# A change to a kernel

A Trainium2 kernel in Tile. Each change is traced through the code before it is run; then its result is given, and at the end why.

## The inputs

From the reference program:

~~~python
D_MODEL = 1024
BATCH = 1
SEQ = 1024
DEPTH = 1
RET_HEADS = 4
RET_DK = 128
RET_DV = 256
RET_CHUNK = 128
SWA_HEADS = 8
SWA_KV_HEADS = 2
SWA_DH = 64
WINDOW = 128
D_FF = 4 * D_MODEL
EPS = 1e-6
RET_QK = RET_HEADS * RET_DK
RET_V = RET_HEADS * RET_DV
SWA_Q = SWA_HEADS * SWA_DH
SWA_KV = SWA_KV_HEADS * SWA_DH
IN_SPLITS = (RET_QK, RET_QK, RET_V, RET_V, SWA_Q, SWA_KV, SWA_KV, D_MODEL, D_MODEL)
D_IN = sum(IN_SPLITS)
SPLIT_IDX = tuple(int(i) for i in np.cumsum(IN_SPLITS)[:-1])
MIX_WIDTH = D_MODEL
POOL_WIDTH = MIX_WIDTH // 2
POOL_WINDOWS = (2, 4, 8, 16)
N_POOL_GROUPS = len(POOL_WINDOWS)
POOL_GROUP_WIDTH = POOL_WIDTH // N_POOL_GROUPS
ATTN_WIDTH = MIX_WIDTH - POOL_WIDTH
HEAD_DIM = 64
N_HEADS = ATTN_WIDTH // HEAD_DIM
IN_WIDTH = POOL_WIDTH + 3 * ATTN_WIDTH + N_HEADS
D_FF_2 = 4 * D_MODEL
BLOCK_Q = 128
LN_EPS = 1e-5
NEG_INF = -1e30
ALPHA = float((2.0 * DEPTH) ** 0.25)
BETA = float((8.0 * DEPTH) ** -0.25)
_drawn_inputs = setup_inputs
def setup_inputs(seed=0):
    out = dict(first_inputs(seed))
    for name, value in second_inputs(seed + 1).items():
        if name != "x":
            out[name + "_2"] = value
    return out
def setup_inputs(seed=0):
    import zlib
    import numpy as np
    out = dict(_drawn_inputs(seed))
    spreads = {}
    factors = {'post_mix_norm': 3.557,
     'pre_mlp_norm': 4.133,
     'post_mlp_norm': 4.521,
     'b_f_2': 4.328,
     'pool_scale_2': 3.191,
     'ln2_b_2': 2.667}
    for name, (base, spread) in spreads.items():
        noise = np.random.default_rng([zlib.crc32(name.encode()), seed]).standard_normal(out[name].shape)
        drawn = base * np.exp(spread * noise) if base else spread * noise
        out[name] = __import__('jax').numpy.asarray(drawn.astype(out[name].dtype))
    for name, factor in factors.items():
        out[name] = (out[name] * factor).astype(out[name].dtype)
    return out
~~~

## The kernel

This version passes the check below. Parts that the changes do not touch are left out, as marked.

~~~python
from contextlib import ExitStack
import numpy as np
import concourse.bass as bass
import concourse.tile as tile
from concourse import mybir
from concourse._compat import with_exitstack
F32 = mybir.dt.float32
R32 = mybir.dt.float32r
BF16 = mybir.dt.bfloat16
AF = mybir.ActivationFunctionType
ALU = mybir.AluOpType
T = 1024
D = 1024
EPS = 1e-6
LN_EPS = 1e-5
ALPHA = float(2.0 ** 0.25)
# ... lines 17 to 20 left out
BIG = 3.0e38
class Act:
    def __init__(self, pool, nk, tag, name):
        self.pool, self.nk, self.tag, self.name = pool, nk, tag, name
        self.t = {}
    def tile(self, part, th, kp):
        key = (part, th, kp)
        if key not in self.t:
            self.t[key] = self.pool.tile(
                [128, 2, 512], R32, tag=self.tag, name=f"{self.name}{part}{th}{kp}")
        return self.t[key]
    def rhs(self, part, k, th):
        return self.tile(part, th, k // 2)[:, k % 2, :]
    def lhs(self, part, k, t):
        return self.tile(part, t // 4, k // 2)[:, k % 2, (t % 4) * 128:(t % 4 + 1) * 128]
@with_exitstack
def body(ctx, tc, I, out, cfg):
    nc = tc.nc
    pool = lambda name, **kw: ctx.enter_context(tc.tile_pool(name=name, **kw))
    cp = pool("const", bufs=1)
    sp = pool("sb", bufs=1)
    pp = pool("ps", bufs=1, space=bass.MemoryType.PSUM)
    dp = pool("dr", bufs=1, space=bass.MemoryType.DRAM)
    B = cfg
    def big(tag, dt=F32, name="big", shape=(128, 1024)):
        return sp.tile(list(shape), dt, tag=tag, name=name, bufs=B[tag])
    def half(tag="e", dt=F32, name="half", shape=(128, 512)):
        return sp.tile(list(shape), dt, tag=tag, name=name, bufs=B[tag])
    def small(w=8, name="small"):
        return sp.tile([128, w], F32, tag="s", name=name, bufs=B["s"])
    def psum(tag, shape=(128, 512)):
        return pp.tile(list(shape), F32, tag=tag, name="ps_" + tag, bufs=B["ps" + tag])
    act = nc.scalar.activation
    tt = nc.vector.tensor_tensor
    stt = nc.vector.scalar_tensor_tensor
    ptt = nc.gpsimd.tensor_tensor
    dma = nc.sync.dma_start
    def copy(out, in_, scale=1.0):
        act(out, in_, AF.Copy, scale=scale)
    def load(src, n=1024, name="raw", tag="raw"):
        t = sp.tile([128, 1040 if tag == "raw" else 1024], F32, tag=tag, name=name, bufs=B[tag])
        dma(out=t[:, :n], in_=src)
        return t
    def split(dst_h, dst_l, src):
        copy(dst_h, src)
        tt(dst_l, src, dst_h.bitcast(F32), ALU.subtract)
    def weights(src, n=1024, tag="w"):
        raw = load(src, n)
        wd = 1040 if tag == "w" else 1024
        h = sp.tile([128, wd], R32, tag=tag, name="wh", bufs=B[tag])
        l = sp.tile([128, wd], R32, tag=tag, name="wl", bufs=B[tag])
# ... lines 72 to 101 stand in the diff
    upper = cp.tile([128, 128], F32, name="upper")
    vec = cp.tile([128, 128], F32, name="vec")
    junk = cp.tile([128, 512], BF16, name="junk")
    dma(out=vec, in_=I["vec"])
    NV = {}
    o = 0
    for nm, w in VEC:
        NV[nm] = vec[:, o:o + w]
        o += w
    mhalf = NV["mhalf"]
    hT = Act(sp, 8, "a", "hT")
    hT.pool = type("P", (), {"tile": lambda self, s, d, tag, name: sp.tile(s, d, tag=tag, name=name, bufs=B[tag])})()
# ... lines 114 to 122 stand in the diff
                g = NV["g_pre"][:, k:k + 1]
# ... lines 124 to 150 stand in the diff
    def ths(th):
        return slice(th * 512, (th + 1) * 512)
    def stack_q(dst):
        def ev(th, ps, scaled=True):
            q = half("e", name="q32")
            H = half("e", R32, name="qH")
            L = half("e", R32, name="qL")
            if scaled:
                tt(q, ps, Rbc[:, ths(th)], ALU.mult)
            else:
                copy(q, ps)
            split(H, L, q)
            for i in range(2):
                s = slice(i * 64, (i + 1) * 64)
                dma(out=dst[i][0:64, ths(th)].bitcast(F32), in_=H[s].bitcast(F32))
                dma(out=dst[i][64:128, ths(th)].bitcast(F32), in_=L[s].bitcast(F32))
        return ev
    def stack_k(dst_h, dst_l):
        def ev(th, ps, scaled=True):
            q = half("e", name="k32")
            H = half("e", R32, name="kH")
            L = half("e", R32, name="kL")
            if scaled:
                tt(q, ps, Rbc[:, ths(th)], ALU.mult)
            else:
                copy(q, ps)
            split(H, L, q)
            for i in range(2):
                s = slice(i * 64, (i + 1) * 64)
                for o in (0, 64):
# ... lines 181 to 239 stand in the diff
    ms_d = [dp.tile([128, T], F32, name=f"ms{m}") for m in range(8)]
    def gate(src, m, dst):
        def ev(th, ps):
# ... lines 243 to 256 stand in the diff
    nc.vector.tensor_scalar(nsink, NV["sinks"], -1.0, None, ALU.mult)
    wA = I["w_in_a"]
    kh = [big("a", R32, "kh") for _ in range(2)]
    kl = [big("a", R32, "kl") for _ in range(2)]
    VVs = [big("a", R32, "VV", (128, 8, 128)) for _ in range(2)]
    ev_k = stack_k(kh, kl)
# ... lines 263 to 266 left out
    def ev_v(th, ps):
        v = half("e", name="v32")
        tt(v, ps, Rbc[:, ths(th)], ALU.mult)
        pt = psum("x", (128, 4, 128))
        for j in range(4):
            nc.tensor.transpose(pt[:, j, :], v[:, j * 128:(j + 1) * 128], ident)
        for g in range(2):
            V = VVs[g][:, 4 * th:4 * th + 4, :]
            split(V[:, :, 0:64], V[:, :, 64:128], pt[:, :, g * 64:(g + 1) * 64])
    for th in range(2):
        unit_half(wk, hT, th, 8, 0, ev_k)
        unit_half(wv, hT, th, 8, 0, ev_v)
    def q_units(g):
        qs = [big("a", R32, "qs") for _ in range(4)]
# ... lines 281 to 297 stand in the diff
        z = load(zs_d[m], name="zs", tag="t")
        act(z[:, :1024], z[:, :1024], AF.Sigmoid)
        def ev(th, ps):
            y = half("e", name="ys")
            tt(y, ps, z[:, ths(th)], ALU.mult)
            dma(out=ms_d[m][:, ths(th)], in_=y)
        for th in range(2):
# ... lines 305 to 327 stand in the diff
            pt = psum("x", (128, 4, 128))
            ps = psum("x", (128, 4, 128))
            for j in range(4):
                c = slice((4 * gq + j) * 128, (4 * gq + j + 1) * 128)
                nc.tensor.transpose(pt[:, j, :], kT[:, c], ident)
            for j in range(4):
                c = slice((4 * gq + j) * 128, (4 * gq + j + 1) * 128)
                nc.tensor.matmul(ps[:, j, :], lhsT=kT[:, c], rhs=qT[:, c], start=True, stop=True)
            kd.append(half("pt", name="kd", shape=(128, 4, 128)))
            copy(kd[-1], pt, scale=NV["ret_kd"][:, h:h + 1])
# ... lines 338 to 354 stand in the diff
                else:
                    nc.vector.tensor_copy(s2, kv)
                s = s2
            st = small(8, "bn")
            mv = small(8, "mv")
            nc.vector.bn_stats(st[:, 0:6], o)
            nc.vector.bn_aggr(mv[:, 0:2], st[:, 0:6])
            tt(mv[:, 2:3], mv[:, 1:2], NV["ret_eps"][:, h:h + 1], ALU.add)
            rsqrt(mv[:, 3:4], mv[:, 2:3])
# ... lines 364 to 379 stand in the diff
        act(z[:, :1024], z[:, :1024], AF.Sigmoid)
        ys = load(ms_d[m], name="ysl", tag="t")
        def ev(th, ps):
            y = half("e", name="yr")
            tt(y, ps, z[:, ths(th)], ALU.mult)
            ptt(y, y, ys[:, ths(th)], ALU.add)
            split(mT.rhs(0, m, th), mT.rhs(1, m, th), y)
        unit_a(I["w_ret_out"][m], retT, ev)
    def out_rows(wsrc):
        return [weights(wsrc[k * 128:(k + 1) * 128, :], tag="t" if k < 3 else "a") for k in range(8)]
    def natural(a, ws, t, ks):
        res = []
        for hf in range(2):
            ps = psum("m")
            mm3(ps, [([a.lhs(0, k, t), a.lhs(1, k, t)], [p[:, ths(hf)] for p in w])
                     for k, w in zip(ks, ws)])
            res.append(ps)
        return res
# ... lines 398 to 403 left out
    def to_act(a, t, halves_of):
        th, o = t // 4, (t % 4) * 128
        for kp in range(4):
            pt = psum("x", (128, 2, 256))
            for kk in range(2):
                for j in range(2):
                    k = 2 * kp + kk
                    nc.tensor.transpose(pt[:, kk, j * 128:(j + 1) * 128],
                                        halves_of[j][k // 4][:, (k % 4) * 128:(k % 4 + 1) * 128], ident)
            split(a.tile(0, th, kp)[:, :, o:o + 256], a.tile(1, th, kp)[:, :, o:o + 256], pt)
    def gain(name):
        t = big("gain", name=name)
        dma(out=t, in_=I[name].partition_broadcast(128))
        return t
    x1_d = [dp.tile([128, D], F32, name=f"x1{t}") for t in range(8)]
    x2_d = [dp.tile([128, D], F32, name=f"x2{t}") for t in range(8)]
    ws = out_rows(I["w_out"])
    g1, g2 = gain("post_mix_norm"), gain("pre_mlp_norm")
    h2T = new_act(8, "h2T")
# ... lines 423 to 436 stand in the diff
        rs = mean_rsqrt(q, EPS)
# ... lines 438 to 447 stand in the diff
            def ev_of(k):
                def ev(th, ps):
                    rl = half("e", name="relu")
                    act(rl, ps, AF.Relu)
                    H, L = uT.rhs(0, k, th), uT.rhs(1, k, th)
                    act(H, rl, AF.Square)
# ... lines 454 to 456 left out
            if g == 0:
                wu = [weights(w_up[k]) for k in range(3)]
                for th in range(2):
                    for k in range(3):
                        unit_half(wu[k], a, th, 8, 0, ev_of(k))
                unit_a(w_up[3], a, ev_of(3))
            else:
                for k in range(4):
                    unit_a(w_up[4 * g + k], a, ev_of(k))
# ... lines 466 to 471 stand in the diff
                    for hf in range(2):
                        tt(acc[t][:, ths(hf)], ps[hf], acc[t][:, ths(hf)], ALU.add)
                if g == 7:
                    final(t, acc[t])
    def first1(t, ps):
        acc = big("a", name="acc")
        for hf in range(2):
            copy(acc[:, ths(hf)], ps[hf])
        return acc
    x2T = new_act(8, "x2T")
    pend = []
# ... lines 483 to 500 stand in the diff
        def ev(t, ps):
# ... lines 502 to 508 stand in the diff
        bp = half("h", name="lsb", shape=(128, 4, 64))
        y, mn, s, z = (ap[:, i, :] for i in range(4))
        q, pre = bp[:, 0, :], bp[:, 1, :]
        f = F.rearrange("p t h -> p (t h)")
        stt(y, f, -1.0, f, ALU.mult, ALU.max)
        act(y, y, AF.Exp, scale=-1.0)
# ... lines 515 to 527 left out
        ones = half("e", name="ones2", shape=(128, 128))
        nc.vector.memset(ones, 1.0)
        ps = psum("x")
        nc.tensor.matmul(ps[:, :64], lhsT=upper, rhs=mn, start=True, stop=False)
        nc.tensor.matmul(ps[:, :64], lhsT=ones, rhs=pre, start=False, stop=True)
        copy(y, ps[:, :64], scale=-8.0)
        ps2 = psum("x")
        nc.tensor.transpose(ps2[:64, :128], y, ident)
        row = half("h", name="crow_sb", shape=(128, 128))
# ... lines 537 to 552 stand in the diff
        split(pw[:, 0, :], pw[:, 1, :], raw[:, :128])
        u = big("t", name="u")
        unit_a(wA2[8 + g], x2T, lambda th, ps: copy(u[:, ths(th)], ps))
        win = 2 << g
        src = u
        for i in range(g + 1):
# ... lines 559 to 568 stand in the diff
            split(H, L, src[:, ths(th)])
            ps = psum("m")
            mm3(ps, [([pw[:, i, :] for i in range(2)], [H, L])])
# ... lines 572 to 657 stand in the diff
            nc.vector.bn_stats(st[:, 6 * hf:6 * hf + 6], zs[hf])
        mv = small(8, "lmv")
        nc.vector.bn_aggr(mv[:, 0:2], st[:, 0:12].rearrange("p (c s) -> p c s", s=6))
        nc.vector.tensor_scalar(mv[:, 2:3], mv[:, 1:2], LN_EPS, None, ALU.add)
        rsqrt(mv[:, 3:4], mv[:, 2:3])
        for hf in range(2):
            z = zs[hf]
# ... lines 665 to 690 stand in the diff
        for hf in range(2):
            stt(acc[:, ths(hf)], xr[:, ths(hf)], ALPHA, ps[hf], ALU.mult, ALU.add)
        return acc
    gb = []
    def final2(t, acc):
        if t == 0:
            gb.append(gain("ln2_g_2"))
            gb.append(gain("ln2_b_2"))
# ... lines 699 to 704 stand in the diff
def _pack_a(w):
    K, N = w.shape
    return np.ascontiguousarray(
        w.reshape(K // 128, 128, N // 128, 128).transpose(2, 1, 0, 3).reshape(N // 128, 128, K))
def _pack_b(w):
# ... lines 710 to 751 left out
    vg = []
# ... lines 753 to 792 left out
    I = {n: nc.dram_tensor(f"in_{n}_dram", a.shape, F32, kind="ExternalInput").ap() for n, a in arrays.items()}
# ... lines 794 to 803 left out
~~~

## The check

Each version is built for the chip and then run in the instruction-level simulator with its race detector on. The run must end, and the outputs must be finite and agree with the reference within bounds. A version can fail by a data race, a semaphore race, a deadlock, NaN or inf, wrong values, a read of memory that it has not written, or a refusal by the build. The simulator fills memory that was never written with NaN and refuses most reads of bytes that still belong to an earlier tile. Tile gives a tile its slot at its first write; tiles of one tag take their slots in the order in which the code first writes them, while other ready work may be reordered; a deadlock over slots is found when the kernel is built.

## Change 1, to the kernel above

~~~diff
--- before.py
+++ after.py
@@ -72,30 +72,60 @@
         split(h[:, :n], l[:, :n], raw[:, :n])
         return h, l
     PASSES = ((0, 0), (0, 1), (1, 0))
-    def mm3(ps, terms):
+    def mm3_steps(ps, terms):
         n = 3 * len(terms)
         i = 0
         for L, R in terms:
             for a, b in PASSES:
                 nc.tensor.matmul(ps, lhsT=L[a], rhs=R[b], start=i == 0, stop=i == n - 1)
                 i += 1
-    def unit_half(w, a, th, nk, off, evict):
+            yield 3
+    def run(steps):
+        for _ in steps:
+            pass
+    def mm3(ps, terms):
+        run(mm3_steps(ps, terms))
+    def half_steps(w, a, th, nk, off, evict):
         ps = psum("m")
-        mm3(ps, [([p[:, off + k * 128:off + (k + 1) * 128] for p in w],
-                  [a.rhs(0, k, th), a.rhs(1, k, th)]) for k in range(nk)])
+        yield from mm3_steps(ps, [([p[:, off + k * 128:off + (k + 1) * 128] for p in w],
+                                   [a.rhs(0, k, th), a.rhs(1, k, th)]) for k in range(nk)])
         evict(th, ps)
-    def unit_a(src, a, evict, nk=8):
+    def unit_half(*args):
+        run(half_steps(*args))
+    def a_steps(src, a, evict, nk=8):
         w = weights(src, nk * 128)
         for th in range(2):
-            unit_half(w, a, th, nk, 0, evict)
-    def unit_b(srcs, a, evict, n):
+            yield from half_steps(w, a, th, nk, 0, evict)
+    def unit_a(*args):
+        run(a_steps(*args))
+    def b_steps(srcs, a, evict, n):
         ws = [weights(s, 4 * n) for s in srcs]
         for t in range(8):
             ps = psum("m")
-            mm3(ps[:, :n], [([a.lhs(0, k, t), a.lhs(1, k, t)],
-                             [p[:, (k % 4) * n:(k % 4 + 1) * n] for p in ws[k // 4]])
-                            for k in range(8)])
+            yield from mm3_steps(ps[:, :n], [([a.lhs(0, k, t), a.lhs(1, k, t)],
+                                              [p[:, (k % 4) * n:(k % 4 + 1) * n] for p in ws[k // 4]])
+                                             for k in range(8)])
             evict(t, ps)
+    def unit_b(*args):
+        run(b_steps(*args))
+    class Filler:
+        def __init__(self):
+            self.q = []
+            self.credit = 0.0
+        def add(self, *steps):
+            self.q.extend(steps)
+        def __call__(self, n):
+            self.credit += n
+            while self.credit > 0 and self.q:
+                try:
+                    self.credit -= next(self.q[0])
+                except StopIteration:
+                    self.q.pop(0)
+            if not self.q:
+                self.credit = 0.0
+        def drain(self):
+            self(1 << 30)
+    fill = Filler()
     def rsqrt(dst, src):
         ptt(dst, src, mhalf[:, 0:1].to_broadcast(list(dst.shape)), ALU.pow)
     ident = cp.tile([128, 128], F32, name="ident")
@@ -114,9 +144,10 @@
     APOOL = hT.pool
     def new_act(nk, name):
         return Act(APOOL, nk, "a", name)
+    ssq = [big("a", name="ssq", shape=(128, 2, 512)) for _ in range(2)]
     def load_xT(th):
         for kp in range(4):
-            raw = load(I["xT"][th, kp], name="xTraw")
+            raw = load(I["xT"][th, kp], name="xTraw", tag="a")
             h, l = hT.tile(0, th, kp), hT.tile(1, th, kp)
             for j in range(2):
                 k = 2 * kp + j
@@ -124,27 +155,33 @@
                 s = raw[:, j * 512:(j + 1) * 512]
                 copy(h[:, j, :], s, scale=g)
                 stt(l[:, j, :], s, g, h[:, j, :].bitcast(F32), ALU.mult, ALU.subtract)
+            S = ssq[th].rearrange("p j t -> p (j t)")
+            if kp == 0:
+                act(S, raw, AF.Square)
+            else:
+                act(raw, raw, AF.Square)
+                ptt(S, S, raw, ALU.add)
     r = cp.tile([128, 8], F32, name="r")
-    ss = small(16, "ss")
     Rbc = big("gain", name="Rbc")
     def sumsq(dst, src_halves):
         for i, s in enumerate(src_halves):
             act(junk, s, AF.Square, accum_out=dst[:, i:i + 1])
     def load_r():
-        for t in range(8):
-            raw = load(I["x"][t * 128:(t + 1) * 128, :], name="xraw")
-            sumsq(ss[:, 2 * t:2 * t + 2], [raw[:, 0:512], raw[:, 512:1024]])
-        ms = small()
-        s2 = ss.rearrange("p (t h) -> p t h", h=2)
-        tt(ms, s2[:, :, 0], s2[:, :, 1], ALU.add)
-        nc.vector.tensor_scalar(ms, ms, 1.0 / D, EPS, ALU.mult, ALU.add)
-        rsqrt(r, ms)
         ones = half("e", name="ones", shape=(128, 128))
         nc.vector.memset(ones, 1.0)
         for th in range(2):
+            S = ssq[th]
+            tt(S[:, 0, :], S[:, 0, :], S[:, 1, :], ALU.add)
             ps = psum("x")
             for j in range(4):
-                dg = half("e", name="dg", shape=(128, 128))
+                nc.tensor.matmul(ps[:, j:j + 1], lhsT=S[:, 0, j * 128:(j + 1) * 128], rhs=ones[:, 0:1],
+                                 start=True, stop=True)
+            rt = r[:, 4 * th:4 * th + 4]
+            nc.vector.tensor_scalar(rt, ps[:, 0:4], 1.0 / D, EPS, ALU.mult, ALU.add)
+            rsqrt(rt, rt)
+            ps = psum("x")
+            for j in range(4):
+                dg = half("h", name="dg", shape=(128, 128))
                 nc.vector.tensor_scalar(dg, ident, r[:, 4 * th + j:4 * th + j + 1], None, ALU.mult)
                 nc.tensor.matmul(ps[:, j * 128:(j + 1) * 128], lhsT=ones, rhs=dg, start=True, stop=True)
             copy(Rbc[:, th * 512:(th + 1) * 512], ps)
@@ -181,59 +218,58 @@
                     dma(out=dst_h[i][o:o + 64, ths(th)].bitcast(F32), in_=H[s].bitcast(F32))
                     dma(out=dst_l[i][o:o + 64, ths(th)].bitcast(F32), in_=L[s].bitcast(F32))
         return ev
-    swa_d = [[dp.tile([128, T], F32, name=f"swa{p}{k}") for k in range(4)] for p in range(2)]
-    def store_heads(dst, o2, heads, cols):
+    swa_d = [[dp.tile([256, T], F32, name=f"swa{p}{g}") for g in range(2)] for p in range(2)]
+    def store_heads(dst, o2, cols):
         for p in range(2):
-            for j, hd in enumerate(heads):
-                dma(out=dst[p][hd // 2][(hd % 2) * 64:(hd % 2 + 1) * 64, cols],
-                    in_=o2[p * 64:(p + 1) * 64, j, :])
-    def swa_attention(g, qs, kh, kl, VV):
-        bias = big("gain", name="bias")
-        dma(out=bias, in_=I["swa_bias"][g])
+            dma(out=dst[p][:, cols].rearrange("(h d) i -> d h i", d=64), in_=o2[p * 64:(p + 1) * 64])
+    def swa_scores(g, n, bias, qs, kh, kl):
+        W = 256 if n else 128
+        j0 = (n - 1) * 128 if n else 0
         b3 = bias.rearrange("p (r j) -> p r j", r=4)
-        for n in range(8):
-            W = 256 if n else 128
-            j0 = (n - 1) * 128 if n else 0
-            p = big("t", name="p", shape=(128, 4, 256))
-            st = small(16, "st")
-            for rr in range(2):
-                ps = psum("x")
-                for j in range(2):
-                    q = qs[2 * rr + j][:, n * 128:(n + 1) * 128]
-                    o = ps[:, j * 256:j * 256 + W]
-                    nc.tensor.matmul(o, lhsT=q, rhs=kh[:, j0:j0 + W], start=True, stop=False)
-                    nc.tensor.matmul(o, lhsT=q, rhs=kl[:, j0:j0 + W], start=False, stop=True)
-                    h = 2 * rr + j
-                    nc.vector.tensor_tensor_reduce(
-                        out=p[:, h, :W], in0=o, in1=b3[:, h, 256 - W:], scale=-0.125,
-                        scalar=nsink[:, 4 * g + h:4 * g + h + 1], op0=ALU.add, op1=ALU.min,
-                        accum_out=st[:, h:h + 1])
+        p = big("t", name="p", shape=(128, 4, 256))
+        st = small(16, "st")
+        for rr in range(2):
+            ps = psum("x")
+            for j in range(2):
+                q = qs[2 * rr + j][:, n * 128:(n + 1) * 128]
+                o = ps[:, j * 256:j * 256 + W]
+                nc.tensor.matmul(o, lhsT=q, rhs=kh[:, j0:j0 + W], start=True, stop=False)
+                nc.tensor.matmul(o, lhsT=q, rhs=kl[:, j0:j0 + W], start=False, stop=True)
+                h = 2 * rr + j
+                nc.vector.tensor_tensor_reduce(
+                    out=p[:, h, :W], in0=o, in1=b3[:, h, 256 - W:], scale=-0.125,
+                    scalar=nsink[:, 4 * g + h:4 * g + h + 1], op0=ALU.add, op1=ALU.min,
+                    accum_out=st[:, h:h + 1])
+        for h in range(4):
+            act(p[:, h, :W], p[:, h, :W], AF.Exp, bias=st[:, h:h + 1], scale=-1.0,
+                accum_out=st[:, 4 + h:5 + h])
+        es = small(8, "es")
+        tt(es[:, 0:4], st[:, 0:4], nsink[:, 4 * g:4 * g + 4], ALU.subtract)
+        act(es[:, 0:4], es[:, 0:4], AF.Exp)
+        tt(es[:, 0:4], es[:, 0:4], st[:, 4:8], ALU.add)
+        nc.vector.reciprocal(es[:, 4:8], es[:, 0:4])
+        for h in range(4):
+            nc.vector.tensor_scalar(p[:, h, :W], p[:, h, :W], es[:, 4 + h:5 + h], None, ALU.mult)
+        return p, j0, W // 128
+    def swa_values(g, n, VV, p, j0, nb):
+        pts = []
+        for b in range(nb):
+            pt = psum("x")
             for h in range(4):
-                act(p[:, h, :W], p[:, h, :W], AF.Exp, bias=st[:, h:h + 1], scale=-1.0,
-                    accum_out=st[:, 4 + h:5 + h])
-            es = small(8, "es")
-            tt(es[:, 0:4], st[:, 0:4], nsink[:, 4 * g:4 * g + 4], ALU.subtract)
-            act(es[:, 0:4], es[:, 0:4], AF.Exp)
-            tt(es[:, 0:4], es[:, 0:4], st[:, 4:8], ALU.add)
-            nc.vector.reciprocal(es[:, 4:8], es[:, 0:4])
-            ptt(p[:, :, :W], p[:, :, :W],
-                es[:, 4:8].rearrange("p (h o) -> p h o", o=1).to_broadcast([128, 4, W]), ALU.mult)
-            nb = W // 128
-            o2 = psum("x")
-            i = 0
-            for b in range(nb):
-                pt = psum("x")
-                for h in range(4):
-                    nc.tensor.transpose(pt[:, h * 128:(h + 1) * 128], p[:, h, b * 128:(b + 1) * 128], ident)
-                H = half("pt", R32, name="PTh")
-                L = half("pt", R32, name="PTl")
-                split(H, L, pt)
-                v = VV[:, j0 // 128 + b, :]
-                nc.tensor.matmul(o2, lhsT=v, rhs=H, start=b == 0, stop=False)
-                nc.tensor.matmul(o2, lhsT=v, rhs=L, start=False, stop=b == nb - 1)
-            os = half("pt", name="os", shape=(128, 4, 128))
-            copy(os.rearrange("p r i -> p (r i)"), o2)
-            store_heads(swa_d, os, range(4 * g, 4 * g + 4), slice(n * 128, (n + 1) * 128))
+                nc.tensor.transpose(pt[:, h * 128:(h + 1) * 128], p[:, h, b * 128:(b + 1) * 128], ident)
+            H = half("pt", R32, name="PTh")
+            L = half("pt", R32, name="PTl")
+            split(H, L, pt)
+            pts.append((H, L))
+            fill(SC)
+        o2 = psum("x")
+        for b, (H, L) in enumerate(pts):
+            v = VV[:, j0 // 128 + b, :]
+            nc.tensor.matmul(o2, lhsT=v, rhs=H, start=b == 0, stop=False)
+            nc.tensor.matmul(o2, lhsT=v, rhs=L, start=False, stop=b == nb - 1)
+        os = half("pt", name="os", shape=(128, 4, 128))
+        copy(os.rearrange("p r i -> p (r i)"), o2)
+        store_heads([swa_d[p][g] for p in range(2)], os, slice(n * 128, (n + 1) * 128))
     nsink = cp.tile([128, 8], F32, name="nsink")
     zr_d = [dp.tile([128, T], F32, name=f"zr{m}") for m in range(8)]
     zs_d = [dp.tile([128, T], F32, name=f"zs{m}") for m in range(8)]
@@ -243,14 +279,41 @@
             z = half("e", name="z")
             tt(z, ps, Rbc[:, ths(th)], ALU.mult)
             dma(out=dst[m][:, ths(th)], in_=z)
-        unit_a(src, hT, ev)
-    def act_from_dram(a, k, tiles):
-        raws = [load(t, name="rel") for t in tiles]
+        return a_steps(src, hT, ev)
+    def act_from_dram(a, k, summands, tag="raw"):
+        raws = []
+        for tiles in summands:
+            t = sp.tile([128, 1040 if tag == "raw" else 1024], F32, tag=tag, name="rel", bufs=B[tag])
+            o = 0
+            for x in tiles:
+                n = x.shape[0]
+                dma(out=t[o:o + n, :1024], in_=x)
+                o += n
+            raws.append(t)
         s = raws[0][:, :1024]
         if len(raws) == 2:
             tt(s, s, raws[1][:, :1024], ALU.add)
         for th in range(2):
             split(a.rhs(0, k, th), a.rhs(1, k, th), s[:, ths(th)])
+    def head_qk(h):
+        qT = big("t", name="qT")
+        kT = big("t", name="kT")
+        for i, dst in enumerate((qT, kT)):
+            unit_a(wA[14 + 2 * h + i], hT,
+                   lambda th, ps: tt(dst[:, ths(th)], ps, Rbc[:, ths(th)], ALU.mult))
+        return qT, kT
+    def head_vg(h):
+        v = [big("t", name="v", shape=(128, 4, 256)) for _ in range(2)]
+        sg = [big("t", name="sg", shape=(128, 4, 256)) for _ in range(2)]
+        def ev_v(t, ps):
+            copy(v[t // 4][:, t % 4, :], ps[:, :256], scale=r[:, t:t + 1])
+        def ev_g(t, ps):
+            s = half("h", name="sig", shape=(128, 256))
+            act(s, ps[:, :256], AF.Sigmoid, scale=r[:, t:t + 1])
+            stt(sg[t // 4][:, t % 4, :], ps[:, :256], r[:, t:t + 1], s, ALU.mult, ALU.mult)
+        unit_b(I["w_in_b"][2 * h], hT, ev_v, 256)
+        unit_b(I["w_in_b"][2 * h + 1], hT, ev_g, 256)
+        return v, sg
     load_xT(0)
     dma(out=ident, in_=I["ident"])
     dma(out=upper, in_=I["upper"])
@@ -281,17 +344,46 @@
         for j in range(2):
             unit_a(wA[2 + 2 * g + j], hT, stack_q(qs[2 * j:2 * j + 2]))
         return qs
-    qs = q_units(0)
-    swa_attention(0, qs, kh[0], kl[0], VVs[0])
-    qs = q_units(1)
-    for m in range(4):
-        gate(wA[6 + m], m, zs_d)
-    swa_attention(1, qs, kh[1], kl[1], VVs[1])
-    for m in range(4, 8):
-        gate(wA[6 + m], m, zs_d)
+    def q_steps(g, qs):
+        for j in range(2):
+            yield from a_steps(wA[2 + 2 * g + j], hT, stack_q(qs[2 * j:2 * j + 2]))
+    def new_qs():
+        return [big("a", R32, "qs") for _ in range(4)]
+    qs = [new_qs(), None]
+    run(q_steps(0, qs[0]))
+    def swa_bias(g):
+        bias = big("gain", name="bias")
+        dma(out=bias, in_=I["swa_bias"][g])
+        return bias
+    items = [(g, n) for g in range(2) for n in range(8)]
+    bias = [swa_bias(0), None]
+    state = {}
+    def scores(i):
+        if i >= len(items):
+            return
+        g, n = items[i]
+        if bias[g] is None:
+            bias[g] = swa_bias(g)
+        state[i] = swa_scores(g, n, bias[g], qs[g], kh[g], kl[g])
+    scores(0)
+    qs[1] = new_qs()
+    fill.add(q_steps(1, qs[1]), *[gate(wA[6 + m], m, zs_d) for m in range(8)])
+    fill(18)
+    scores(1)
     swaT = new_act(4, "swaT")
-    for k in range(4):
-        act_from_dram(swaT, k, [swa_d[0][k], swa_d[1][k]])
+    def load_swa(g):
+        for k in range(2):
+            act_from_dram(swaT, 2 * g + k, [[swa_d[p][g][k * 128:(k + 1) * 128, :]] for p in range(2)], "t")
+    for i, (g, n) in enumerate(items):
+        fill(SA)
+        scores(i + 2)
+        fill(SB)
+        swa_values(g, n, VVs[g], *state.pop(i))
+        if i == 10:
+            load_swa(0)
+    load_swa(1)
+    fill.drain()
+    qk0 = head_qk(0)
     for m in range(8):
         if m % 2 == 0:
             w = weights(I["w_swa_out"][m // 2])
@@ -305,23 +397,6 @@
             unit_half(w, swaT, th, 4, (m % 2) * 512, ev)
     retT = new_act(8, "retT")
     gamma = 1.0 - np.exp2(-5.0 - np.arange(RET_H))
-    def head_proj(h):
-        qT = big("t", name="qT")
-        kT = big("t", name="kT")
-        for i, dst in enumerate((qT, kT)):
-            unit_a(wA[14 + 2 * h + i], hT,
-                   lambda th, ps: tt(dst[:, ths(th)], ps, Rbc[:, ths(th)], ALU.mult))
-        v = [big("t", name="v", shape=(128, 4, 256)) for _ in range(2)]
-        sg = [big("t", name="sg", shape=(128, 4, 256)) for _ in range(2)]
-        def ev_v(t, ps):
-            copy(v[t // 4][:, t % 4, :], ps[:, :256], scale=r[:, t:t + 1])
-        def ev_g(t, ps):
-            s = half("h", name="sig", shape=(128, 256))
-            act(s, ps[:, :256], AF.Sigmoid, scale=r[:, t:t + 1])
-            stt(sg[t // 4][:, t % 4, :], ps[:, :256], r[:, t:t + 1], s, ALU.mult, ALU.mult)
-        unit_b(I["w_in_b"][2 * h], hT, ev_v, 256)
-        unit_b(I["w_in_b"][2 * h + 1], hT, ev_g, 256)
-        return qT, kT, v, sg
     def retention(h, qT, kT, v, sg):
         AT, kd = [], []
         for gq in range(2):
@@ -338,17 +413,27 @@
             AT.append(half("pt", name="AT", shape=(128, 4, 128)))
             stt(AT[-1], ps, NV["ret_w"][:, h:h + 1],
                 upper.rearrange("p (o i) -> p o i", o=1).to_broadcast([128, 4, 128]), ALU.mult, ALU.mult)
+        fill(RP)
         s = None
+        ys = {}
+        def finish(n):
+            pt = psum("x")[:, :256]
+            for j in range(2):
+                nc.tensor.transpose(pt[:, j * 128:(j + 1) * 128], ys[n][:, j * 128:(j + 1) * 128], ident)
+            H, L = (retT.tile(p, n // 4, h)[:, :, (n % 4) * 128:(n % 4 + 1) * 128] for p in range(2))
+            split(H, L, pt.rearrange("p (k i) -> p k i", k=2))
         for n in range(8):
             c = slice(n * 128, (n + 1) * 128)
             vn = v[n // 4][:, n % 4, :]
+            if n < 7:
+                kv = psum("x")[:, :256]
+                nc.tensor.matmul(kv, lhsT=kd[n // 4][:, n % 4, :], rhs=vn, start=True, stop=True)
             o = psum("x")[:, :256]
             nc.tensor.matmul(o, lhsT=AT[n // 4][:, n % 4, :], rhs=vn, start=True, stop=n == 0)
+            fill(RC)
             if n:
                 nc.tensor.matmul(o, lhsT=qT[:, c], rhs=s, start=False, stop=True)
             if n < 7:
-                kv = psum("x")[:, :256]
-                nc.tensor.matmul(kv, lhsT=kd[n // 4][:, n % 4, :], rhs=vn, start=True, stop=True)
                 s2 = half("h", name="state", shape=(128, 256))
                 if n:
                     stt(s2, s, float(gamma[h] ** 128), kv, ALU.mult, ALU.add)
@@ -364,16 +449,18 @@
             y = half("h", name="ret_y", shape=(128, 256))
             stt(y, o, mv[:, 0:1], sg[n // 4][:, n % 4, :], ALU.subtract, ALU.mult)
             copy(y, y, scale=mv[:, 3:4])
-            pt = psum("x")[:, :256]
-            for j in range(2):
-                nc.tensor.transpose(pt[:, j * 128:(j + 1) * 128], y[:, j * 128:(j + 1) * 128], ident)
-            H, L = (retT.tile(p, n // 4, h)[:, :, (n % 4) * 128:(n % 4 + 1) * 128] for p in range(2))
-            split(H, L, pt.rearrange("p (k i) -> p k i", k=2))
+            ys[n] = y
+            fill(RC)
+            if n:
+                finish(n - 1)
+        fill(RC)
+        finish(7)
     for h in range(RET_H):
-        hp = head_proj(h)
-        retention(h, *hp)
-        for m in (2 * h, 2 * h + 1):
-            gate(wA[22 + m], m, zr_d)
+        qk = head_qk(h) if h else qk0
+        vg = head_vg(h)
+        fill.add(*[gate(wA[22 + m], m, zr_d) for m in (2 * h, 2 * h + 1)])
+        retention(h, *qk, *vg)
+        fill.drain()
     mT = new_act(8, "mT")
     for m in range(8):
         z = load(zr_d[m], name="zr", tag="t")
@@ -423,14 +510,16 @@
     prev = []
     for t in range(8):
         ps = natural(mT, ws, t, range(8))
-        xr = load(I["x"][t * 128:(t + 1) * 128, :], name="xres")
+        if t in (3, 5, 7):
+            to_act(h2T, t - 3, prev[t - 3:t - 1])
+        xr = load(I["x"][t * 128:(t + 1) * 128, :], name="xres", tag="t")
         q = small()
         sumsq(q, ps)
         rs = mean_rsqrt(q, EPS)
         xs = [half("e" if t % 2 else "pt", name="x1") for _ in range(2)]
         for hf in range(2):
             stt(xs[hf], ps[hf], rs, g1[:, ths(hf)], ALU.mult, ALU.mult)
-            ptt(xs[hf], xs[hf], xr[:, ths(hf)], ALU.add)
+            (ptt if t < 6 else tt)(xs[hf], xs[hf], xr[:, ths(hf)], ALU.add)
             dma(out=x1_d[t][:, ths(hf)], in_=xs[hf])
         q = small()
         sumsq(q, xs)
@@ -438,10 +527,8 @@
         for hf in range(2):
             stt(xs[hf], xs[hf], rs, g2[:, ths(hf)], ALU.mult, ALU.mult)
         prev.append(xs)
-        if len(prev) == 2:
-            to_act(h2T, t - 1, prev)
-            prev = []
-    def mlp(a, w_up, w_dn, first, final):
+    to_act(h2T, 6, prev[6:8])
+    def mlp(a, w_up, w_dn, first, final, late=lambda t: None):
         acc = [None] * 8
         for g in range(8):
             uT = new_act(4, "uT")
@@ -466,6 +553,8 @@
             ws = [weights(w_dn[(4 * g + k) * 128:(4 * g + k + 1) * 128, :], tag="t" if k < 3 else "w") for k in range(4)]
             for t in range(8):
                 ps = natural(uT, ws, t, range(4))
+                if g == 7:
+                    late(t)
                 if g == 0:
                     acc[t] = first(t, ps)
                 else:
@@ -483,18 +572,21 @@
     def final1(t, acc):
         if t == 0:
             pend.append(gain("post_mlp_norm"))
-        xr = load(x1_d[t], name="x1r")
+        xr = load(x1_d[t], name="x1r", tag="t")
         hv = [acc[:, ths(0)], acc[:, ths(1)]]
         q = small()
         sumsq(q, hv)
         rs = mean_rsqrt(q, EPS)
         stt(acc, acc, rs, pend[0], ALU.mult, ALU.mult)
-        ptt(acc, acc, xr[:, :1024], ALU.add)
+        (ptt if t < 6 else tt)(acc, acc, xr[:, :1024], ALU.add)
         dma(out=x2_d[t], in_=acc)
         pend.append(hv)
-        if t % 2:
-            to_act(x2T, t - 1, pend[-2:])
-    mlp(h2T, I["w_up"], I["w_down"], first1, final1)
+        if t == 7:
+            to_act(x2T, 6, pend[7:9])
+    def late1(t):
+        if t in (3, 5, 7):
+            to_act(x2T, t - 3, pend[t - 2:t])
+    mlp(h2T, I["w_up"], I["w_down"], first1, final1, late1)
     VV = [[big("a", R32, "VV2", (128, 2, 4, 128)) for _ in range(4)] for _ in range(2)]
     F = cp.tile([128, 8, 8], F32, name="F")
     def unit_v(b):
@@ -502,7 +594,7 @@
             V = VV[b][t // 2][:, t % 2]
             split(V[:, :, 0:64], V[:, :, 64:128], ps[:, 0:256].rearrange("p (h d) -> p h d", h=4))
             tt(F[:, t, 4 * b:4 * b + 4], ps[:, 256:260], NV["b_f"][:, 4 * b:4 * b + 4], ALU.add)
-        unit_b(I["w_in2_b"][b], x2T, ev, 260)
+        return b_steps(I["w_in2_b"][b], x2T, ev, 260)
     crow_d = dp.tile([64, 128], F32, name="crow")
     def decay_sums():
         ap = half("h", name="lsa", shape=(128, 4, 64))
@@ -537,16 +629,12 @@
         copy(row[:64, :], ps2[:64, :128])
         dma(out=crow_d, in_=row[:64, :])
     wA2 = I["w_in2_a"]
-    def qk_pair(m):
-        qs = [big("a", R32, "qs2") for _ in range(2)]
-        kh = [big("a", R32, "kh2") for _ in range(2)]
-        kl = [big("a", R32, "kl2") for _ in range(2)]
+    def qk_steps(m, qs, kh, kl):
         eq, ek = stack_q(qs), stack_k(kh, kl)
-        unit_a(wA2[2 * m], x2T, lambda th, ps: eq(th, ps, False))
-        unit_a(wA2[2 * m + 1], x2T, lambda th, ps: ek(th, ps, False))
-        return qs, kh, kl
+        yield from a_steps(wA2[2 * m], x2T, lambda th, ps: eq(th, ps, False))
+        yield from a_steps(wA2[2 * m + 1], x2T, lambda th, ps: ek(th, ps, False))
     pool_d = [dp.tile([128, T], F32, name=f"pool{g}") for g in range(4)]
-    att_d = [[dp.tile([128, T], F32, name=f"att{p}{k}") for k in range(4)] for p in range(2)]
+    att_d = [[dp.tile([64, T], F32, name=f"att{p}{h}") for h in range(8)] for p in range(2)]
     def pool_unit(g):
         raw = load(I["pool_w"][g], 128)
         pw = half("h", R32, name="poolw", shape=(128, 2, 128))
@@ -559,10 +647,12 @@
             st = 1 << i
             dst = big("t", name="win")
             ptt(dst[:, st:], src[:, st:], src[:, :T - st], ALU.add)
-            nc.vector.tensor_copy(dst[:, :st], src[:, :st])
+            nc.gpsimd.tensor_copy(dst[:, :st], src[:, :st])
             src = dst
         tt(src[:, :16], src[:, :16], NV["pool_fix"][:, 16 * g:16 * g + 16], ALU.mult)
         stt(src, src, 1.0 / win, u, ALU.mult, ALU.subtract)
+        return src, pw
+    def pool_mix(g, src, pw):
         for th in range(2):
             H = half("e", R32, name="dh")
             L = half("e", R32, name="dl")
@@ -572,86 +662,140 @@
             o = half("e", name="po")
             copy(o, ps, scale=NV["pool_scale"][:, g:g + 1])
             dma(out=pool_d[g][:, ths(th)], in_=o)
-    cmask = [None, None]
-    def att_head(h, q, kh, kl):
+    def att_bias(h):
         cb = big("gain", name="cb", shape=(128, 8, 128))
         dma(out=cb, in_=crow_d.rearrange("(t h) j -> h t j", h=8)[h].partition_broadcast(128))
-        cbf = cb.rearrange("p t j -> p (t j)")
-        if cmask[0] is None:
-            idr = cp.tile([128, 128], R32, name="identr")
-            copy(idr, ident)
-            mr = cp.tile([128, 128], R32, name="maskr")
-            raw = load(I["causal"], 128)
-            copy(mr, raw[:, :128])
-            cmask[0], cmask[1] = idr, mr
-        for a in range(4):
-            ps_ = []
-            st = small(16, "st2")
-            for ii in range(2):
-                i = 2 * a + ii
-                W = (i + 1) * 128
-                p = big("t", name="p2")
-                qi = q[:, i * 128:(i + 1) * 128]
-                prev = BIG
-                for c0 in range(0, W, 512):
-                    cw = min(512, W - c0)
-                    s = psum("x")
-                    diag = c0 + cw == W
-                    nc.tensor.matmul(s[:, :cw], lhsT=qi, rhs=kh[:, c0:c0 + cw], start=True, stop=False)
-                    nc.tensor.matmul(s[:, :cw], lhsT=qi, rhs=kl[:, c0:c0 + cw], start=False, stop=not diag)
-                    if diag:
-                        nc.tensor.matmul(s[:, cw - 128:cw], lhsT=cmask[0], rhs=cmask[1], start=False, stop=True)
-                    nm = st[:, 4 * ii + c0 // 512:4 * ii + c0 // 512 + 1]
-                    nc.vector.tensor_tensor_reduce(
-                        out=p[:, c0:c0 + cw], in0=s[:, :cw], in1=cbf[:, c0:c0 + cw], scale=-0.125,
-                        scalar=prev, op0=ALU.add, op1=ALU.min, accum_out=nm)
-                    prev = nm
-                act(p[:, :W], p[:, :W], AF.Exp, bias=prev, scale=-1.0, accum_out=st[:, 8 + ii:9 + ii])
-                ps_.append(p)
-            nc.vector.reciprocal(st[:, 10:12], st[:, 8:10])
-            for ii in range(2):
-                W = (2 * a + ii + 1) * 128
-                ptt(ps_[ii][:, :W], ps_[ii][:, :W], st[:, 10 + ii:11 + ii].to_broadcast([128, W]), ALU.mult)
-            o2 = psum("x")
-            for jp in range(a + 1):
-                blocks = [(0, 0), (0, 1), (1, 0), (1, 1)] if jp < a else [(0, 0), (0, 1), (1, 1)]
-                pt = psum("x")
-                for s_, (jj, ii) in enumerate(blocks):
-                    j = 2 * jp + jj
-                    nc.tensor.transpose(pt[:, s_ * 128:(s_ + 1) * 128], ps_[ii][:, j * 128:(j + 1) * 128], ident)
-                n = len(blocks) * 128
-                H = half("pt", R32, name="PTh2")
-                L = half("pt", R32, name="PTl2")
-                split(H[:, :n], L[:, :n], pt[:, :n])
-                for jj in range(2):
-                    j = 2 * jp + jj
-                    v = VV[h // 4][j // 2][:, j % 2, h % 4, :]
-                    oc = o2[:, 0:256] if (jp < a or jj == 0) else o2[:, 128:256]
-                    pc = slice(jj * 256, min(jj * 256 + 256, n))
-                    for P_ in (H, L):
-                        nc.tensor.matmul(oc, lhsT=v, rhs=P_[:, pc], start=j == 0 and P_ is H,
-                                         stop=j == 2 * a + 1 and P_ is L)
-            os = half("pt", name="os2", shape=(128, 1, 256))
-            copy(os[:, 0, :], o2[:, :256])
-            store_heads(att_d, os, [h], slice(a * 256, (a + 1) * 256))
-    unit_v(0)
-    unit_v(1)
+        return cb.rearrange("p t j -> p (t j)")
+    def att_scores(a, cb, q, kh, kl):
+        ps_ = []
+        st = small(16, "st2")
+        for ii in range(2):
+            i = 2 * a + ii
+            W = (i + 1) * 128
+            p = big("t", name="p2")
+            qi = q[:, i * 128:(i + 1) * 128]
+            prev = BIG
+            for c0 in range(0, W, 512):
+                cw = min(512, W - c0)
+                s = psum("x")
+                diag = c0 + cw == W
+                nc.tensor.matmul(s[:, :cw], lhsT=qi, rhs=kh[:, c0:c0 + cw], start=True, stop=False)
+                nc.tensor.matmul(s[:, :cw], lhsT=qi, rhs=kl[:, c0:c0 + cw], start=False, stop=not diag)
+                if diag:
+                    nc.tensor.matmul(s[:, cw - 128:cw], lhsT=identr, rhs=maskr, start=False, stop=True)
+                nm = st[:, 4 * ii + c0 // 512:4 * ii + c0 // 512 + 1]
+                nc.vector.tensor_tensor_reduce(
+                    out=p[:, c0:c0 + cw], in0=s[:, :cw], in1=cb[:, c0:c0 + cw], scale=-0.125,
+                    scalar=prev, op0=ALU.add, op1=ALU.min, accum_out=nm)
+                prev = nm
+            act(p[:, :W], p[:, :W], AF.Exp, bias=prev, scale=-1.0, accum_out=st[:, 8 + ii:9 + ii])
+            ps_.append(p)
+        nc.vector.reciprocal(st[:, 10:12], st[:, 8:10])
+        for ii in range(2):
+            W = (2 * a + ii + 1) * 128
+            nc.vector.tensor_scalar(ps_[ii][:, :W], ps_[ii][:, :W], st[:, 10 + ii:11 + ii], None, ALU.mult)
+        return ps_
+    def att_values(h, a, ps_):
+        o2 = psum("x")
+        def pv(jp, n, H, L):
+            for jj in range(2):
+                j = 2 * jp + jj
+                v = VV[h // 4][j // 2][:, j % 2, h % 4, :]
+                oc = o2[:, 0:256] if (jp < a or jj == 0) else o2[:, 128:256]
+                pc = slice(jj * 256, min(jj * 256 + 256, n))
+                for P_ in (H, L):
+                    nc.tensor.matmul(oc, lhsT=v, rhs=P_[:, pc], start=j == 0 and P_ is H,
+                                     stop=j == 2 * a + 1 and P_ is L)
+        pend = None
+        for jp in range(a + 1):
+            blocks = [(0, 0), (0, 1), (1, 0), (1, 1)] if jp < a else [(0, 0), (0, 1), (1, 1)]
+            pt = psum("x")
+            for s_, (jj, ii) in enumerate(blocks):
+                j = 2 * jp + jj
+                nc.tensor.transpose(pt[:, s_ * 128:(s_ + 1) * 128], ps_[ii][:, j * 128:(j + 1) * 128], ident)
+            n = len(blocks) * 128
+            H = half("pt", R32, name="PTh2")
+            L = half("pt", R32, name="PTl2")
+            split(H[:, :n], L[:, :n], pt[:, :n])
+            fill(FB[h // 2])
+            if pend:
+                pv(*pend)
+            pend = (jp, n, H, L)
+        fill(FA[h // 2])
+        pv(*pend)
+        os = half("pt", name="os2", shape=(128, 1, 256))
+        copy(os[:, 0, :], o2[:, :256])
+        store_heads([att_d[p][h] for p in range(2)], os, slice(a * 256, (a + 1) * 256))
+    identr = cp.tile([128, 128], R32, name="identr")
+    copy(identr, ident)
+    maskr = cp.tile([128, 128], R32, name="maskr")
+    raw = load(I["causal"], 128)
+    copy(maskr, raw[:, :128])
+    def new_qk():
+        return tuple([big("a", R32, nm) for _ in range(2)] for nm in ("qs2", "kh2", "kl2"))
+    run(unit_v(0))
+    u0 = pool_unit(0)
+    u3 = pool_unit(3)
+    run(unit_v(1))
     decay_sums()
-    nxt = qk_pair(0)
-    extra = {0: [0], 1: [], 2: [], 3: [1, 2, 3]}
-    for m in range(4):
-        qs, kh, kl = nxt
-        for i in range(2):
-            att_head(2 * m + i, qs[i], kh[i], kl[i])
-        if m < 3:
-            nxt = qk_pair(m + 1)
-        for g in extra[m]:
-            pool_unit(g)
+    pool_mix(0, *u0)
+    u2 = pool_unit(2)
+    pool_mix(3, *u3)
+    u1 = pool_unit(1)
+    pool_mix(2, *u2)
+    qk = [new_qk()]
+    run(qk_steps(0, *qk[0]))
+    pool_mix(1, *u1)
     catT = new_act(8, "catT")
-    for k in range(4):
-        act_from_dram(catT, k, [pool_d[k]])
-    for k in range(4):
-        act_from_dram(catT, 4 + k, [att_d[0][k], att_d[1][k]])
+    part = []
+    rows2 = {}
+    def out_row(wsrc, k, tag):
+        return weights(wsrc[k * 128:(k + 1) * 128, :], tag=tag)
+    def part_steps():
+        for k in range(NP):
+            act_from_dram(catT, k, [[pool_d[k]]])
+        ws = [out_row(I["w_out_2"], k, "w") for k in range(NP)]
+        for t in range(8):
+            xr = load(x2_d[t], name="x2r")
+            part.append(big("a", name="part"))
+            for hf in range(2):
+                ps = psum("m")
+                yield from mm3_steps(ps, [([catT.lhs(0, k, t), catT.lhs(1, k, t)],
+                                           [p[:, ths(hf)] for p in ws[k]]) for k in range(NP)])
+                stt(part[t][:, ths(hf)], xr[:, ths(hf)], ALPHA, ps, ALU.mult, ALU.add)
+    def att_load(k):
+        act_from_dram(catT, 4 + k, [att_d[p][2 * k:2 * k + 2] for p in range(2)], "raw")
+    items = [(m, i, a) for m in range(4) for i in range(2) for a in AORD]
+    state = {}
+    cbs = {}
+    def scores(n):
+        if n >= len(items):
+            return
+        m, i, a = items[n]
+        h = 2 * m + i
+        if h not in cbs:
+            cbs[h] = att_bias(h)
+        qs, kh, kl = qk[m]
+        state[n] = att_scores(a, cbs[h], qs[i], kh[i], kl[i])
+    scores(0)
+    scores(1)
+    for n, (m, i, a) in enumerate(items):
+        if n % 8 == 0:
+            if m < 3:
+                qk.append(new_qk())
+                fill.add(qk_steps(m + 1, *qk[m + 1]))
+            if m == 3:
+                fill.add(part_steps())
+                att_load(0)
+                att_load(1)
+        if n == 27:
+            att_load(2)
+        fill(FA[m])
+        scores(n + 2)
+        fill(FA[m])
+        att_values(2 * m + i, a, state.pop(n))
+    att_load(3)
+    fill.drain()
     def layer_norm(zs, g, b, full=None):
         st = small(16, "lst")
         for hf in range(2):
@@ -665,26 +809,27 @@
             nc.vector.tensor_scalar(z, z, mv[:, 0:1], mv[:, 3:4], ALU.subtract, ALU.mult)
             ptt(z, z, g[:, ths(hf)], ALU.mult)
             ptt(z, z, b[:, ths(hf)], ALU.add)
-    ws = out_rows(I["w_out_2"])
+    for k in range(NP, 4):
+        act_from_dram(catT, k, [[pool_d[k]]])
+    ws = [out_row(I["w_out_2"], k, "t" if k < 7 else "a") for k in range(NP, 8)]
     lg, lb = gain("ln1_g_2"), gain("ln1_b_2")
     x3T = new_act(8, "x3T")
     accs = []
     prev = []
     for t in range(8):
-        ps = natural(catT, ws, t, range(8))
-        xr = load(x2_d[t], name="x2r")
+        ps = natural(catT, ws, t, range(NP, 8))
+        if t in (3, 5, 7):
+            to_act(x3T, t - 3, prev[t - 3:t - 1])
         zs = [half("e" if t % 2 else "pt", name="z1") for _ in range(2)]
         for hf in range(2):
-            stt(zs[hf], xr[:, ths(hf)], ALPHA, ps[hf], ALU.mult, ALU.add)
+            tt(zs[hf], ps[hf], part[t][:, ths(hf)], ALU.add)
         layer_norm(zs, lg, lb)
         x3 = dp.tile([128, D], F32, name=f"x3{t}")
         for hf in range(2):
             dma(out=x3[:, ths(hf)], in_=zs[hf])
         accs.append(x3)
         prev.append(zs)
-        if len(prev) == 2:
-            to_act(x3T, t - 1, prev)
-            prev = []
+    to_act(x3T, 6, prev[6:8])
     def first2(t, ps):
         acc = big("a", name="acc2")
         xr = load(accs[t], name="x3r")
@@ -699,6 +844,12 @@
         layer_norm([acc[:, ths(0)], acc[:, ths(1)]], *gb)
         dma(out=out[t * 128:(t + 1) * 128, :], in_=acc)
     mlp(x3T, I["w_mlp1"], I["w_mlp2"], first2, final2)
+AORD = (3, 2, 1, 0)
+NP = 3
+FA = (2.2, 2.2, 2.2, 3.2)
+FB = FA
+SA, SB, SC = 8, 6, 8
+RP, RC = 12, 4.5
 VEC = [("g_pre", 8), ("sinks", 8), ("b_f", 8), ("pool_scale", 4), ("ret_w", 4), ("ret_kd", 4),
        ("ret_eps", 4), ("mhalf", 1), ("pool_fix", 64)]
 CFG = {"a": 32, "t": 7, "e": 4, "pt": 4, "h": 4, "raw": 2, "w": 6, "gain": 2, "s": 20, "psm": 4, "psx": 4}
~~~

### Trace

**Step 1. The hunks in order.**
- Matmul helpers become generators that `yield 3` per term; a `Filler` spends credit on them. PSUM tag "m".
- `load_xT` accumulates squares in `ssq` (two tiles, tag "a"); its raw tile moves to "a".
- `load_r` gets the token sums by a matmul against `ones`; `dg` moves to tag "h".
- `swa_d` becomes [256, T] per group; `swa_attention` splits into scores and values, with `fill(SC)` inside.
- `gate` returns steps; `act_from_dram` takes summands of row pieces and a tag.
- The sliding-window loop runs scores two items ahead, with `q_steps(1)` and eight gates as filler.
- Retention issues `kv` earlier and its transposes one chunk late, with fills.
- `to_act` is deferred in the output projection, in `final1` (through `late1`) and in `x3T`; `xres` and `x1r` move to tag "t".
- The second block splits `pool_unit`, the attention and `qk_steps`; `part_steps` precomputes NP = 3 rows; constants FA, FB, SA, SB, SC, RP, RC are added.

**Step 2. Generators and filler.** A half is 8 terms at `yield 3`, so 24 credits; `evict(th, ps)` runs only when the generator is resumed after its last term. A unit is two halves, 48; `qk_steps` and `q_steps` are two units, 96. `while self.credit > 0` overshoots by less than 3. The evictions never call `fill`, so no generator re-enters itself. Lazy arguments are parameters (`g, qs`, `m, dst`), so no loop variable goes stale.

**Step 3. `ssq`.** Does `raw` match `S`? With tag "a", `load` builds 1024 columns, and `S` is `p (j t)` = 1024. `kp == 0` writes S first, then three adds follow on GpSimd, all in SBUF. In `load_r` the matmul has K = 128, M = 128, N = 1, and each column is its own single-matmul group. By the Trainium skill's PSUM page a `first_mm` clears bits, not data, so columns 0 to 2 survive the later starts. `ssq[1]` needs `load_xT(1)` before `load_r`; those calls are in left-out lines 263 to 266, so this stays unseen.

**Step 4. Sliding window, order of writes.** Is `qs[1]` complete before `scores(8)`? That call comes at i = 6. Credit until then: `fill(18)`, item 0 gives 8+6+8 = 22, items 1 to 5 give 8+6+16 = 30 each, then SA = 8: 18+22+150+8 = 198. The need is 96, and 198 also covers the last eviction. Closed by the count. Gates finish by `fill.drain()`, before `z = load(zs_d[m], ...)`.

**Step 5. Sliding window, slots.** Tag "a": hT 16, kh/kl/VVs 6, qs 4+4, total 30 of 32. At i = 10 `load_swa(0)` takes 4 more, after qs[0] was last read by `scores(7)` at i = 5. Tag "gain": Rbc plus one bias; `swa_bias(1)` is first written at i = 6, after bias[0]'s last read. Tag "pt": four H/L tiles, then `os`, whose copy depends on the matmuls that release them. `store_heads` gives [64, 4, 128] on both sides. These hold.

**Step 6. Retention.** Tag "h": at chunk n the live tiles are state n−1, y n−1, state n and y n, four of four; `finish(n - 1)` then frees one. hT and retT fill 32 of "a", and swaT is read out before. `o` stays open across `fill(RC)`, but the filler writes only "m" banks. No fault.

**Step 7. Deferred `to_act`.** At t = 3 the slice is `prev[0:2]`, at 5 `prev[2:4]`, at 7 `prev[4:6]`, then `prev[6:8]`. In `late1`, pend[0] is the gain, so `pend[1:3]` at t = 3 is t0 and t1; at t = 7 `final1` takes `pend[7:9]`. Tag "t" holds six weight tiles and one residual: 7. Indices agree.

**Step 8. Second attention: is `qk[m+1]` complete before its first scores?** `items` is eight entries per m, with a in order 3, 2, 1, 0 for each head. The look-ahead calls `scores(n + 2)`, so item 8 (m = 1, i = 0, a = 3) is scored in trip n = 6. Its filler, `fill.add(qk_steps(m + 1, *qk[m + 1]))`, is added at n = 0 with credit 0.

Credit per trip: `fill(FA[m])` twice, `fill(FB[h // 2])` a+1 times, `fill(FA[h // 2])` once, so (a+4) × 2.2.
- n = 0: 15.4
- n = 1: 13.2, sum 28.6
- n = 2: 11.0, sum 39.6
- n = 3: 8.8, sum 48.4
- n = 4: 15.4, sum 63.8
- n = 5: 13.2, sum 77.0
- n = 6, before `scores(8)`: 2.2, sum 79.2

At 79.2 the filler has made 27 yields (81): 16 for the Q unit, 8 for K at th = 0, and 3 of the 8 terms for K at th = 1. The `ek(1, ...)` eviction needs credit past 96. No drain stands between: `fill.drain()` comes only after the whole loop.

**Step 9. What `scores(8)` reads.** For a = 3, rows i = 6 and 7 give W = 896 and 1024. For c0 = 512 the matmul takes `rhs=kh[:, c0:c0 + cw]`, columns 512 to 895 and then 512 to 1023, and the same from `kl`. Those columns are written only by `dma(out=dst_h[i][o:o + 64, ths(th)]...)` with th = 1, which the code issues later. At this read only columns 0 to 511 of the new kh[0] and kl[0] have been written. Could Tile order the read behind that write? It tracks dependences on accesses already traced; the later write becomes a write-after-read, so the read goes first. `scores(9)` at n = 7 stands at 88.0 + 2.2 = 90.2, also short of 96.

**Step 10. Whose bytes are they?** Tag "a" holds x2T 16, VV 8 and qk[0] 6 = 30; new qs take it to 32. K's th = 0 eviction comes past credit 72, in trip n = 5 after `scores(7)` (which stood at 66.0), so its slots are ones that qk[0] released. No slot cycle arises from this. The second halves of kh and kl therefore hold an earlier tile's bytes, or untouched memory: no value of this tile.

**Step 11. Remaining places.** `decay_sums` in tag "h" sits beside pw0 and pw3: lsa and lsb make four, and `row` is copied after their last visible reads, though lines 515 to 527 are left out. `cb` uses two "gain" slots, one per adjacent head. For m = 1 and 2 the same 96 against 79.2 recurs.

**Step 12. Weighing.** The short K fill before `scores(8)` follows from the printed constants on every schedule, since the trace order itself puts the read before the write. The unseen order of `load_xT(1)` and `load_r` is only a possibility. No cycle over slots and no illegal operand was found to come earlier. The forecast is that the run will be refused at a read of the unwritten half of kh or kl for the second head pair.

Verdict before the run: it reads memory that it has not written, or goes out of bounds (chance of passing: 4 in 100).

### Result

The version deadlocked.

~~~text
DeadlockException: Deadlock detected!
Tile rel_15215 (needed by I-15216, InstDMACopy from kernel.py::290) is waiting for a slot of tag 'raw' of pool 'sb' (bufs=2); all of that tag's slots are held by rel_15212, x2r_15190.
Tile ps_m_15379 (needed by I-15380, InstMatmult from kernel.py::80) is waiting for a slot of tag 'm' of pool 'ps' (bufs=4); all of that tag's slots are held by ps_m_15193, ps_m_15257, ps_m_15288, ps_m_15336.
Tile ln2_g_2_20150 (needed by I-20151, InstDMACopy from kernel.py::503) is waiting for a slot of tag 'gain' of pool 'sb' (bufs=2); all of that tag's slots are held by ln1_b_2_15616, ln1_g_2_15614.
If the tiles on a line above must be live at the same time, raise bufs= for their tag or give some of them another tag.
  line 952, in kernel: nc = program(arrays)
  line 946, in program: with tile.TileContext(nc) as tc:
~~~

## Trying a fix

On tag 'raw', rel_15215 waits while rel_15212 and x2r_15190 hold both slots. Trips n = 24 to 26 give 18 × 3.2 = 57.6 credits, so `part_steps` has made 20 yields and stands in t = 3, hf = 0: x2r is loaded, `part[3]` unwritten. `att_load(2)` then writes catT's last four tiles of "a" ahead of `part[3]`. They need both rel tiles; rel_15215 needs x2r released; x2r's reader writes `part[3]`, whose slot comes after catT's. The four "m" banks back up behind it. Loading x2r after the first half's matmuls breaks the cycle without more buffers. Two further faults: the last `ws` puts rows 3 to 6, eight tiles, in "t" with 7 slots; and step 8's count of 79.2 against 96 stands. Row 6 can move, and K must be finished before `scores(n + 2)` crosses pairs.

~~~diff
--- before.py
+++ after.py
@@ -757,5 +757,4 @@
         ws = [out_row(I["w_out_2"], k, "w") for k in range(NP)]
         for t in range(8):
-            xr = load(x2_d[t], name="x2r")
             part.append(big("a", name="part"))
             for hf in range(2):
@@ -763,4 +762,6 @@
                 yield from mm3_steps(ps, [([catT.lhs(0, k, t), catT.lhs(1, k, t)],
                                            [p[:, ths(hf)] for p in ws[k]]) for k in range(NP)])
+                if hf == 0:
+                    xr = load(x2_d[t], name="x2r")
                 stt(part[t][:, ths(hf)], xr[:, ths(hf)], ALPHA, ps, ALU.mult, ALU.add)
     def att_load(k):
@@ -792,4 +793,6 @@
             att_load(2)
         fill(FA[m])
+        if m < 3 and n % 8 == 6:
+            fill.drain()
         scores(n + 2)
         fill(FA[m])
@@ -812,5 +815,5 @@
     for k in range(NP, 4):
         act_from_dram(catT, k, [[pool_d[k]]])
-    ws = [out_row(I["w_out_2"], k, "t" if k < 7 else "a") for k in range(NP, 8)]
+    ws = [out_row(I["w_out_2"], k, "t" if k < 6 else "a") for k in range(NP, 8)]
     lg, lb = gain("ln1_g_2"), gain("ln1_b_2")
     x3T = new_act(8, "x3T")
~~~

A pause before `part[t]` is written now holds no x2r, and a later pause waits only for matmuls with free "m" banks. The drain at n = 6, 14 and 22 follows the scores that release the old K tiles, so all four new ones have slots. The last weights take six of 7 "t" slots; "a" then holds catT 12, part 8 and weights 4, 24 of 32, and catT's first half frees six for x3T. The left-out lines remain the main risk. Chance of passing: 77 in 100.

The patched version passed the check.

The pass bears out that the build deadlock is gone; the patched version was not run on a chip. The patch cures the fault without more buffers. It gives up loading `x2r` ahead of the first half's matmuls, and the drain bunches the last five of 32 `qk_steps` yields at trips 6, 14 and 22. Moving the `rel` tiles off "raw" was another place. The three parts of the patch were run only together, so the pass does not show what each does alone.

## Why change 1 failed

The rule is a settled one of the builder: tiles of one tag are first written in code order, so a tile not yet written waits for those written before it in the code. Before the change nothing was suspended: each trip loaded `x2r` and read it out in the same trip, and all of `catT` was written before the first of them.

Two further rules stand behind the other hunks. Tiles that are all read by each accumulation group of a loop are live together when the loop has more groups than PSUM slots, as here with four "m" banks, so their tag needs a slot for each: the last `ws` asked for eight in "t". And a read is ordered only behind writes traced before it: `scores(8)` was traced before the second K eviction, so no wait for those columns could arise.

On a chip. The build stops while the instructions are being ordered, so no program exists and nothing reaches a chip.

On a chip. The build stops while the instructions are being ordered, so no program exists and nothing reaches a chip.

The trace in hindsight. Step 11, "Remaining places", never visited `part_steps`, `att_load` or the last `ws`, though Step 1 listed `part_steps`. Step 10's "No slot cycle arises from this" examined only the `qk` tiles. It went unchecked that a suspended filler can hold a "raw" slot while `att_load(2)` asks for both. The printed values would have shown it: FA 3.2, `yield 3`, NP = 3, the call at `n == 27`, two "raw" slots, and `catT` and `part` both in tag "a". The `"t" if k < 7` of the last weights needed only a count against 7 slots.

The arithmetic of Steps 8 and 9 recounts correctly: 79.2 against 96 before `scores(8)`. That fault is real by the code but was never run, since the build stopped first; the patched version drains the filler there. Step 12 went wrong in its forecast of a refused read: its search for a cycle over slots had not tried the filler's own tiles, and the build stopped on one.

To carry over. When a change suspends a generator between a tile's load and its last reader, find by credit count where it stands at each outside call, and check which slots it holds, whether that call needs one of them, and whether that call first writes a tile of a tag the generator has yet to write.
